# A change to a kernel

A Trainium2 kernel in raw Bass. Each change is traced through the code before it is run; then its result is given, and at the end why.

## The inputs

From the reference program:

~~~python
D_MODEL = 1024
BATCH = 1
SEQ = 512
DEPTH = 2
HEAD_DIM = 64
D_MIX = D_MODEL
DN_HEADS = 6
DN_WIDTH = DN_HEADS * HEAD_DIM
FX_HEADS = 6
FX_WIDTH = FX_HEADS * HEAD_DIM
POOL_GROUPS = 4
POOL_WIDTH = D_MIX - DN_WIDTH - FX_WIDTH
POOL_GROUP_DIM = POOL_WIDTH // POOL_GROUPS
POOL_WINDOWS = (2, 4, 8, 16)
CONV_WIDTH = 4
DN_CHUNK = 64
FX_BLOCK = 128
D_FF = 2816
N_EXPERTS = 8
TOP_K = 2
D_FF_EXPERT = 1536
N_DENSE = (DEPTH + 1) // 2
N_MOE = DEPTH // 2
EPS = 1e-6
N_IN = 4 * DN_WIDTH + 2 * DN_HEADS + 3 * FX_WIDTH + FX_HEADS + POOL_WIDTH
F32 = jnp.float32
DEPTH_2 = 1
CHUNK = 64
N_MEM = 256
A_HEADS = 8
A_HEAD_DIM = 64
A_WIDTH = A_HEADS * A_HEAD_DIM
DECAY_LORA = 64
AAA_LORA = 64
GATE_LORA = 128
LNX_EPS = 64e-5
B_BLOCKS = 8
B_WIDTH = 512
B_BLOCK_DIM = B_WIDTH // B_BLOCKS
B_CONV = 4
LRU_C = 8.0
X_HEADS = 4
X_HEAD_DIM = D_MODEL // X_HEADS
FFN_CONV = 3
NORM_EPS = 1e-6
RWKV_COLS = 3 * A_WIDTH + DECAY_LORA + AAA_LORA + GATE_LORA
_drawn_inputs = setup_inputs
def setup_inputs(seed=0):
    out = dict(first_inputs(seed))
    for name, value in second_inputs(seed + 1).items():
        if name != "x":
            out[name + "_2"] = value
    return out
def setup_inputs(seed=0):
    import zlib
    import numpy as np
    out = dict(_drawn_inputs(seed))
    spreads = {}
    factors = {'fx_qnorm': 3.849,
     'fx_knorm': 3.444,
     'b_in_2': 2.725,
     'k_k_2': 8.0,
     'k_a_2': 3.254,
     'lnx_g_2': 4.09,
     'lnx_b_2': 8.0,
     'conv_b_b_2': 3.892,
     'b_rg_a_2': 8.0,
     'b_rg_x_2': 8.0,
     'norm_x_g_2': 8.0,
     'norm_mem_g_2': 7.849,
     'ffn_conv_b_2': 33.618,
     'norm_ffn_g_2': 8.0}
    for name, (base, spread) in spreads.items():
        noise = np.random.default_rng([zlib.crc32(name.encode()), seed]).standard_normal(out[name].shape)
        drawn = base * np.exp(spread * noise) if base else spread * noise
        out[name] = __import__('jax').numpy.asarray(drawn.astype(out[name].dtype))
    for name, factor in factors.items():
        out[name] = (out[name] * factor).astype(out[name].dtype)
    return out
~~~

## The kernel

This version passes the check below. Parts that the changes do not touch are left out, as marked.

~~~python
import math
from contextlib import ExitStack
import concourse.bass as bass
from concourse import mybir
F32 = mybir.dt.float32
F32R = mybir.dt.float32r
ALU = mybir.AluOpType
ACT = mybir.ActivationFunctionType
AX = mybir.AxisListType
P = 128
T = 512
D = 1024
DT = D // P
TT = T // P
# ... lines 15 to 18 left out
BANK = 512
SLOT = 3 * DT * P
EARLY, EARLY_AT = DT // 2 * 3 * P, 223_200
class Machine:
# ... lines 23 to 26 left out
        self.all_banks = None
        self.free_sems, self.cleared_sems = [], []
    def name(self, what):
        self.phases += 1
        return f"{what}_{self.phases}"
# ... lines 32 to 37 stand in the diff
        self.m, self.nc, self.what, self.sems, self.tensors = m, m.nc, m.name(what), [], 0
    def sb(self, name, shape, dt=F32):
        self.tensors += 1
        return self.enter_context(self.nc.sbuf_tensor(f"{self.what}_{self.tensors}_{name}", shape, dt))
    def banks(self):
        return self.m.all_banks
    def sem(self, name):
        s = self.m.free_sems.pop() if self.m.free_sems else self.nc.alloc_semaphore(f"{name}_{self.what}_{len(self.sems)}")
# ... lines 46 to 64 left out
    rows, i = [], m.ins
# ... lines 66 to 90 left out
def setup_phase(m, persist):
# ... lines 92 to 96 left out
    m.ident = persist.sb("ident", [P, P])
    m.ones = persist.sb("ones", [P, P])
# ... lines 99 to 108 left out
    with Phase(m, "setup") as ph:
        stage = ph.sb("stage", [P, stages, P])
        xs, rows = ph.sb("xs", [P, TT, D]), ph.sb("rows", [P, 3 * P])
        ps = ph.banks()
# ... lines 113 to 128 left out
        def _(pool):
            pool.memset(stage[:, :, :], 0.0).then_inc(zeroed, 1)
            pool.memset(m.ident[:, :], 0.0).then_inc(const, 1)
            pool.memset(m.ones[:, :], 1.0).then_inc(const, 1)
# ... lines 133 to 138 left out
            pool.affine_select(out=m.ident[:, :], in_=m.ident[:, :], compare_op=ALU.not_equal, fill=1.0, base=0,
# ... lines 140 to 151 left out
        def _(pe):
            pe.wait_ge(const, 7)
            for t in range(TT):
                pe.wait_ge(x_landed[t], 16)
                for k in range(DT):
                    last = pe.transpose(ps[:, k, t * P:(t + 1) * P], xs[:, t, k * P:(k + 1) * P], m.ident[:, :])
# ... lines 158 to 160 left out
            for s in range(stages):
                pe.wait_ge(copied_odd if s % 2 else copied_even, s // 2 + 1)
                pe.transpose(ps[:, s, 0:P], stage[:, s, :], m.ident[:, :]).then_inc(turned, 1)
# ... lines 164 to 181 left out
class Deferred:
    def __init__(self, m, ph, ps, x, gain, hi, lo, n=T, full=None, rstd=None, keep=None):
# ... lines 184 to 229 left out
    def sum_up(self, pe):
        if not self.known:
            pe.wait_ge(self.added_all, 1)
            pe.matmul(self.sums, self.m.ones[:, :], self.sq[:, 0, :], start=True, stop=True).then_inc(self.summed, 1)
# ... lines 234 to 251 left out
class Split:
    late = ()
    weights_ahead = False
    def __init__(self, ph, tiles, hi, lo):
        self.tiles, self.hi, self.lo = tiles, hi, lo
        self.rounded, self.done = ph.sem("y_rounded"), ph.sem("y_done")
# ... lines 258 to 261 left out
    def rounded_tile(self, pe, t):
        pe.wait_ge(self.rounded, t + 1)
    def roots(self, act, weights):
        for t, y in enumerate(self.tiles):
            if t in self.weights_before:
                weights(act, self.weights_before[t])
            act.activation(self.hi[:, t, :], y, ACT.Copy).then_inc(self.rounded, 1)
    def scale(self, dve, weights):
        for t, y in enumerate(self.tiles):
            if t in self.weights_before:
                weights(dve, self.weights_before[t])
            dve.wait_ge(self.rounded, t + 1)
# ... lines 274 to 288 left out
class LateSplit(Split):
    late = (0, 1, 2)
    order = (4, 5, 6, 7, 3)
    def __init__(self, ph, z, logs, hi, lo):
        self.z, self.logs, self.hi, self.lo = z, logs, hi, lo
        self.rooted, self.scaled, self.rounded, self.done = (ph.sem(f"z_{n}") for n in ("rooted", "scaled", "rounded", "done"))
# ... lines 295 to 301 left out
    def round_tiles(self, act):
        for t in self.late:
            act.wait_ge(self.scaled, t + 1)
            act.activation(self.hi[:, t, :], self.z[:, t, :], ACT.Copy).then_inc(self.rounded, 1)
    def rest_tiles(self, dve):
# ... lines 307 to 309 left out
        for t in self.late:
            dve.wait_ge(self.rounded, t + 1)
# ... lines 312 to 320 left out
class Early:
    def __init__(self, m, at):
        self.tile = m.nc.alloc_sbuf_tensor_at("early", [P, EARLY], F32, offset=at)
        self.landed, self.sent = m.nc.alloc_semaphore("early_landed"), 0
    def load(self, sp, sources):
        kt, width, at = sources[0].shape[1], sum(src.shape[2] for src in sources), 0
        for src in sources:
            sp.dma_start(self.view(kt, width)[:, :, at:at + src.shape[2]], src).then_inc(self.landed, 16)
# ... lines 329 to 335 left out
        self.dve, self.act, self.kt, self.n, self.loads = dve, act, kt, n, loads
        self.after, self.tiles_a_group = after, tiles_a_group
# ... lines 338 to 370 left out
def dense_phase(m, make_jobs, what="dense", first=None, then=None, slot_size=SLOT):
    nc = m.nc
    with Phase(m, what) as ph:
# ... lines 374 to 376 left out
        ps = ph.banks()
        landed = [[ph.sem(f"landed{s}{q}") for q in range(2)] for s in range(2)]
        first = first and first(ph, ps[:, 7:8])
        rounded, split, full, taken = (ph.sem(s) for s in ("rounded", "split", "full", "taken"))
# ... lines 381 to 424 left out
        def _(sp):
            for j, job in enumerate(jobs):
                def body(i, k, j=j, job=job):
                    slot, unit, _ = place(j, i, k)
                    sp.wait_ge(split, unit * 2 + 2)
                    sources = job.load(i * 2 + k)
                    assert len(sources) == sum(job.loads)
                    for q in range(2):
                        first = 0
                        if q == 0 and is_early(j, i, k):
                            sp.nop().then_inc(landed[slot][q], 16)
# ... lines 436 to 441 left out
            if then:
                sp.wait_ge(split, 5)
# ... lines 444 to 450 left out
        def walk(eng, split_group, empty, before, then, at_first, after_second, extra, opened=None):
# ... lines 452 to 500 left out
        def _(act):
            def round_unit(j, i, k, halves=(0, 1)):
                slot, unit, land = place(j, i, k)
                act.wait_ge(full, unit + 1)
                for q in halves:
# ... lines 506 to 508 left out
                    act.activation(jobs[j].view(w_hi[slot], q), raw_view(j, i, k, q), ACT.Copy).then_inc(rounded, 1)
# ... lines 510 to 518 left out
            def round_part(act, n):
                if n == 0:
                    act.wait_ge(m.early.landed, early_landed)
                act.activation(part_of(jobs[0].view(w_hi[0], 0), n), part_of(raw_view(0, 0, 0, 0), n), ACT.Copy
                               ).then_inc(rounded if n else part_rounded, 1)
# ... lines 524 to 529 left out
        def _(dve):
            dve.nop().then_inc(split, 4)
            dve.nop().then_inc(taken, 2)
            def rest_unit(j, i, k, halves=(0, 1)):
                slot, unit, _ = place(j, i, k)
                for q in halves:
                    dve.wait_ge(rounded, unit * 2 + (q + 1))
                    dve.tensor_tensor(jobs[j].view(w_lo[slot], q), raw_view(j, i, k, q), jobs[j].view(w_hi[slot], q).bitcast(F32),
                                      ALU.subtract).then_inc(split, 1)
# ... lines 539 to 549 left out
            def rest_part(dve, n):
                dve.wait_ge(rounded if n else part_rounded, 1)
                dve.tensor_tensor(part_of(jobs[0].view(w_lo[0], 0), n), part_of(raw_view(0, 0, 0, 0), n),
                                  part_of(jobs[0].view(w_hi[0], 0), n).bitcast(F32), ALU.subtract).then_inc(split if n else part_split, 1)
# ... lines 554 to 558 left out
        def _(pe):
            def open_tile(out, job, order):
# ... lines 561 to 563 left out
                def high(n):
                    t = order[n]
                    pe.wait_ge(part_rounded if t in parts[0] else rounded, 1)
# ... lines 567 to 569 left out
                def low_weight(n):
# ... lines 571 to 573 left out
                    else:
                        pe.wait_ge(split, 5)
# ... lines 576 to 602 left out
            pe.nop().then_inc(full, 2)
            if first:
                turn_identity(m, pe, ps[:, bank(0, 0), 0:P], 8)
            for j, job in enumerate(jobs):
                def body(i, k, j=j, job=job):
# ... lines 608 to 612 left out
                    for f in range(2 if job.by_rows else 0):
                        out = ps[:, bank(j, k) + f, 0:job.nf * P]
                        for t in range(job.kt):
                            q, at = t // job.heads, t % job.heads
                            if f == 0 and at == 0:
                                pe.wait_ge(split, unit * 2 + (q + 5))
# ... lines 619 to 629 left out
                    for tiles, f in [(tiles, f) for tiles in passes for f in range(job.nf)]:
# ... lines 631 to 637 left out
                        if opens and f == job.heads and tiles is passes[0]:
                            hi, lo, out = job.view(w_hi[0], 1), job.view(w_lo[0], 1), ps[:, bank(j, k) + f, 0:job.n]
                            pe.wait_ge(rounded, 2)
# ... lines 641 to 655 left out
                        for t in tiles:
# ... lines 657 to 663 left out
                            cols = slice(at * P, (at + 1) * P)
# ... lines 665 to 681 left out
def swiglu_jobs(m, ph, ps, buffers, norm, gate, up, down, ft, first):
    hid_hi, hid_lo, s, h = buffers
    scaled, silu_done, h_done, h_rounded = (ph.sem(n) for n in ("scaled", "silu_done", "h_done", "h_rounded"))
# ... lines 685 to 714 left out
    half = 11
# ... lines 716 to 725 left out
    m.before = persist.sb("before", [P, CH])
# ... lines 727 to 756 left out
        for half in halves:
# ... lines 758 to 760 left out
    for half in halves:
# ... lines 762 to 768 left out
        for half in halves:
# ... lines 770 to 776 left out
def chunk_phase(m, r):
# ... lines 778 to 780 left out
    with Phase(m, "chunk") as ph:
# ... lines 782 to 784 left out
        ps = ph.banks()
# ... lines 786 to 793 left out
        rows = lambda k: slice(k * HD, (k + 1) * HD)
        chunk = lambda t, half: slice(t * P + half * CH, t * P + (half + 1) * CH)
        cols = lambda p, k: slice(p * P + k * HD, p * P + (k + 1) * HD)
# ... lines 797 to 971 left out
def scan_and_read_phase(m, r, then):
# ... lines 973 to 977 left out
    with Phase(m, "scan") as ph:
        ps = ph.banks()
        u_full, u_new, s_full, s_dec, s_new, crossed, inside = (
# ... lines 981 to 983 left out
        rows = lambda k: slice(k * HD, (k + 1) * HD)
# ... lines 985 to 1098 left out
def turn_part(m, ph, ps, pairs, n=T, banks=8):
# ... lines 1100 to 1103 left out
        for k, (src, _, tile) in enumerate(tiles):
# ... lines 1105 to 1110 left out
        for k, (_, dst, tile) in enumerate(tiles):
# ... lines 1112 to 1134 left out
    return Job(groups, nf, load, hi if hi is not None else m.act_hi, lo if lo is not None else m.act_lo, dve, n=more.get("n", T))
def add_job(m, w, ps, nf=2):
# ... lines 1137 to 1149 left out
def woven_phase(m, what, make_groups, first, make_aside):
    nc = m.nc
    with Phase(m, what) as ph:
# ... lines 1153 to 1156 left out
        ps = ph.banks()
# ... lines 1158 to 1160 left out
        rounded, split, full, taken = (ph.sem(s) for s in ("rounded", "split", "full", "taken"))
# ... lines 1162 to 1168 left out
        bank = lambda g: 4 * (g % 2)
        early_landed = m.early.sent
        landed_by, total = [], [0, 0, 0]
        for h, (g, _) in enumerate(halves):
# ... lines 1173 to 1315 left out
        ph.sem(n) for n in ("tap", "conv", "silu", "squared", "summed", "logged", "rooted", "normed"))
    (fsquared, fsummed, flogged, frooted, fnormed) = (
        ph.sem(n) for n in ("fsquared", "fsummed", "flogged", "frooted", "fnormed"))
    g_act, g_dve, rows_done, spread, made, turned, kept = (
        ph.sem(n) for n in ("g_act", "g_dve", "rows_done", "spread", "made", "turned", "kept"))
# ... lines 1321 to 1377 left out
    def keep(act, n, dst, p, bank=7):
# ... lines 1379 to 1518 left out
        for rows, total in ((slice(0, HD), into), (slice(HD, P), src)):
# ... lines 1520 to 1597 left out
    def turn(pe, src, p, bank=7):
# ... lines 1599 to 1674 left out
        ph.sem(s) for s in ("v_turned", "v_kept", "even_copied", "even_own", "odd_own", "odd_keys"))
    scored, causal, topped, exped, inverse, normed, turned, kept, out_full, out_kept = (
        ph.sem(s) for s in ("scored", "causal", "topped", "exped", "inverse", "normed", "turned", "kept", "out_full", "out_kept"))
# ... lines 1678 to 1809 left out
def dn_core_phase(m, layer, r, fx, ready, then):
    nc = m.nc
    pairs, L = 3, 6
    with Phase(m, "core") as ph:
# ... lines 1814 to 1817 left out
        ps = ph.banks()
# ... lines 1819 to 1827 left out
        weighed, squared, summed, logged, rounded, split = (
            ph.sem(s) for s in ("weighed", "squared", "summed", "logged", "rounded", "split"))
# ... lines 1830 to 1832 left out
        rows = lambda k: slice(k * HD, (k + 1) * HD)
        chunk = lambda t, half: slice(t * P + half * CH, t * P + (half + 1) * CH)
        cols = lambda p, k: slice(p * P + k * HD, p * P + (k + 1) * HD)
# ... lines 1836 to 2027 left out
        def _(act):
# ... lines 2029 to 2051 left out
            for t, tile in reversed(list(enumerate(ready))):
                if t == 2:
                    act.wait_ge(attention.out_kept, attention.PAIRS)
                act.activation(m.act_hi[:, pairs + t, :], tile, ACT.Copy).then_inc(rounded, 1)
# ... lines 2056 to 2064 left out
            for p in range(pairs):
                act.wait_ge(summed, p + 1)
                act.wait_ge(weighed, p + 1)
                act.activation(r.y_t[:, p, :], ps[:, 4 + p, :], ACT.Ln, scale=1.0 / HD, bias=m.eps[:, 0:1]).then_inc(logged, 1)
        @block.vector
        def _(dve):
# ... lines 2071 to 2137 left out
            for n, (t, tile) in enumerate(reversed(list(enumerate(ready)))):
                dve.wait_ge(rounded, n + 1)
                dve.tensor_tensor(m.act_lo[:, pairs + t, :], tile, m.act_hi[:, pairs + t, :].bitcast(F32), ALU.subtract).then_inc(split, 1)
# ... lines 2141 to 2145 left out
            for p in range(pairs - 1):
                dve.wait_ge(y_kept, p + 1)
                dve.scalar_tensor_tensor(out=r.z_t[:, p, :], in0=r.y_t[:, p, :], scalar=col(m, f"dn_onorm_{layer}"), in1=r.z_t[:, p, :],
                                         op0=ALU.mult, op1=ALU.mult).then_inc(weighed, 1)
# ... lines 2150 to 2155 left out
            last.then_inc(weighed, 1)
def gate_sources(m, l, rows=slice(0, DT)):
# ... lines 2158 to 2184 left out
            r.last = s.sb("last", [P, 3, NCH])
# ... lines 2186 to 2216 left out
QUAD = P // 4
SLOTS = P + QUAD
ITEMS = (2 * T + EXPERTS * (SLOTS - 1)) // SLOTS
ITEM_COLS = 16
PICKED = 2 * P
ROUTE_AT = 181_248
class Route:
    EARLY = 6
    GAIN = "norm2_1"
    def __init__(self, m):
# ... lines 2227 to 2229 left out
        self.squared, self.added, self.weighted = (m.nc.alloc_semaphore(f"route_{n}") for n in ("squared", "added", "weighted"))
# ... lines 2231 to 2256 left out
def route_phase(m, route, x_tok, x_rows, place, lists, table, slots, spare, piece):
# ... lines 2258 to 2260 left out
    with Phase(m, "route") as ph:
# ... lines 2262 to 2278 left out
        mine, shift, before = (ph.sb(n, [P, N]) for n in ("mine", "shift", "before"))
        RUN, PROB, NTH, ONE = (slice(32 * q, 32 * q + E) for q in range(4))
        DEEP = 3 * 32 + E
        ps = ph.banks()
# ... lines 2283 to 2318 left out
        def _(act):
# ... lines 2320 to 2324 left out
            act.activation(no_root[:, 1:2], m.ones[:, 0:1], ACT.Exp)
# ... lines 2326 to 2346 left out
        def _(pe):
            def turn(n):
# ... lines 2349 to 2351 left out
                for k in range(4):
                    last = pe.transpose(ps[:, 2 + n % RING, k * P:(k + 1) * P], h[:, 4 * half + k, t * P:(t + 1) * P], m.ident[:, :])
# ... lines 2354 to 2364 left out
            for t in range(TT):
                of_tile = slice(t * QUAD, t * QUAD + E)
                last = pe.transpose(ps[:, 4 + t, 0:E], by_expert[of_tile, :], m.ident[of_tile, of_tile])
            last.then_inc(logits_full, 1)
            pe.wait_ge(route.added, DT - 1)
            for t in range(TT):
                last = pe.matmul(ps[:, 0, t:t + 1], acc[:, t * P:(t + 1) * P], m.ones[:, 0:1], start=True, stop=True)
# ... lines 2372 to 2376 left out
            turn_identity(m, pe, ps[:, 1, 0:P], TURNS[0])
            pe.wait_ge(v_done, STEPS["prob"])
            for b, src in ((0, chosen), (7, chosen), (1, prob)):
                for t in range(TT):
                    last = pe.transpose(ps[0:E, b, t * P:(t + 1) * P], src[:, t, :], m.ident[:, :])
# ... lines 2382 to 2389 left out
            turn_identity(m, pe, ps[:, 5, 0:P], TURNS[1])
# ... lines 2391 to 2397 left out
            pe.matmul(ps[0:1, 7, N:N + 1], m.ones[0:E, 0:1], tiles[0:E, :], start=True, stop=True).then_inc(made, 1)
        @block.vector
        def _(dve):
# ... lines 2401 to 2449 left out
            step(dve.tensor_tensor_scan(run[0:E, :], m.ones[0:E, 0:1].to_broadcast([E, T]), ps[0:E, 0, :], 0.0, ALU.mult, ALU.add))
# ... lines 2451 to 2455 left out
            step(dve.tensor_copy(lists[:, :, :, 0], own_i[:, :, :]))
            step(dve.tensor_copy(slots[:, 0:P], ints[:, :]))
            step(dve.tensor_copy(slots[:, P:PICKED].rearrange("p (c n) -> p c n", c=4), more_ints[:, :, :]))
# ... lines 2459 to 2471 left out
            step(dve.tensor_copy(lists[:, :, :, 1], result(1)))
            step(dve.scalar_tensor_tensor(out=lists[:, :, :, 2], in0=result(2), scalar=float(T), in1=lists[:, :, :, 0],
# ... lines 2474 to 2476 left out
def experts_phase(m, x_rows, y_rows, place, lists, table, slots, spare, piece, then):
    nc = m.nc
    PAIRS = 3
    A, B = 2 * PAIRS, 4
# ... lines 2481 to 2485 left out
        for half in group:
# ... lines 2487 to 2498 left out
    with Phase(m, "experts") as ph:
# ... lines 2500 to 2506 left out
        pick, slot_weight = ph.sb("pick", [P, TT, PICKED]), ph.sb("slot_weight", [P, 2])
        of_slot, row_of_slot = ph.sb("of_slot", [P, 2, 3]), ph.sb("row_of_slot", [P, 2], mybir.dt.uint32)
        way_back, way_of_slot = ph.sb("way_back", [P, 4]), ph.sb("way_of_slot", [P, 3], mybir.dt.uint32)
        xg_o, h_o, y_o = ph.sb("xg_o", [QUAD, D]), ph.sb("h_o", [P, P]), ph.sb("y_o", [P, 2, P])
        xo, ho = ph.sb("xo", [P, DT, QUAD]), ph.sb("ho", [P, 2 * A, QUAD])
        xg = ph.sb("xg", [P, D])
        xg_hi, xg_lo = ph.sb("xg_hi", [P, DT, P], F32R), ph.sb("xg_lo", [P, DT, P], F32R)
# ... lines 2514 to 2527 stand in the diff
        block = ph.enter_context(nc.Block())
        four = lambda bank: ps[:, bank, :].rearrange("p (a n) -> p a n", a=4)
        turned_o = lambda: ps[:, 5, 0:P].rearrange("p (c s) -> p c s", c=4)
        turned_x = lambda: ps[:, 3, 0:DT * QUAD].rearrange("p (k s) -> p k s", k=DT)
        lists_of = lambda: ps[:, 3, 0:6].rearrange("p (o c) -> p o c", o=2)
# ... lines 2533 to 2535 left out
        @block.sync
        def _(sp):
            def load(i, v, e):
                c = v % U
# ... lines 2540 to 2545 stand in the diff
                        sp.dma_start(dst[:, :, :, :], (gate, up)[c % 2][:, bass.ds(e, 1), rows, c // 2 * BANK:(c // 2 + 1) * BANK]
                                     ).then_inc(landed[ring], 16)
                    else:
                        half, part = down_units[c - A]
                        dst = raw[ring][:, 0:SLOT_B // 2].rearrange("p (o k n) -> p o k n", o=1, k=3)
                        rows = slice(3 * q, 3 * q + 3)
                        sp.dma_start(dst[:, :, :, :],
# ... lines 2553 to 2559 stand in the diff
                for v in range(1, A):
                    load(i, v, e)
                e = expert()
                for v in range(A, U):
                    load(i, v, e)
                load(i, U, sp.value_load(table[0:1, 1:][:, bass.ds(i, 1)], min_val=0, max_val=EXPERTS - 1))
# ... lines 2566 to 2571 left out
            sp.wait_ge(raw_used, n * HALVES + 14)
            load_back(0)
            sp.wait_ge(all_sent, 1)
            load_back(1)
            m.early.load(sp, then)
        def landed_by(i, half):
            before = sum(ring_of(g) == ring_of(half) for g in range(half))
            return i * (16 * USES[ring_of(half)]) + 16 * (before + 1)
# ... lines 2580 to 2592 stand in the diff
                pool.wait_ge(y_kept_second, n + 2)
                pool.sem_inc(y_asked, 1)
                pool.indirect_dma_start(y_rows[:, :], bass.IndirectOffsetOnAxis(ap=way_of_slot[:, 0:1], axis=0), y[:, :], None
                                        ).then_inc(y_landed, 16)
                pool.wait_ge(yo_kept, n * 2 + 4)
                pool.sem_inc(y_asked, 1)
                for half in range(2):
                    pool.indirect_dma_start(pieces, bass.IndirectOffsetOnAxis(ap=way_of_slot[:, 1 + half:2 + half], axis=0), y_o[:, half, :], None
                                            ).then_inc(y_landed, 16)
                pool.wait_ge(y_landed, n * 48 + 48)
                pool.sem_inc(y_free, 1)
# ... lines 2604 to 2607 left out
            pool.sem_inc(all_sent, 1)
        @block.scalar
        def _(act):
            def round_half(i, v, q):
                n = halves(v)
                ring = ring_of(2 * v + q)
                act.wait_ge(landed[ring], landed_by(i, 2 * v + q))
                if q == 0:
                    act.wait_ge(used, i * U + (v + 1))
                s = slice(q * n, (q + 1) * n)
# ... lines 2618 to 2631 stand in the diff
                    if v < A and v % 2 == 0:
# ... lines 2633 to 2638 stand in the diff
                    if v in (2, 4, 6):
                        j = v // 2 - 1
                        act.wait_ge(h_turned, i * PAIRS + (j + 2))
                        act.activation(ht_hi[:, 4 * j:4 * j + 4, :], four(2 + j % 2), ACT.Copy).then_inc(ht_rounded, 1)
                        act.activation(ho[:, 4 * j:4 * j + 4, :], turned_o(), ACT.Copy).then_inc(ho_done, 1)
                    if v == U - 2:
                        round_gathered(i + 1)
                        act.wait_ge(weighed, i + 1)
                        act.wait_ge(y_free, i + 1)
                        act.wait_ge(used, i * U + (U + 1))
                        act.activation(y[:, 0:BANK], ps[:, 6, :], ACT.Copy, scale=slot_weight[:, 0:1]).then_inc(y_kept_first, 1)
                act.wait_ge(raw_used, i * HALVES + (HALVES + 2 * (U - 1)))
                act.activation(y_o[:, 0, :], ps[:, 4, 0:P], ACT.Copy, scale=slot_weight[:, 1:2]).then_inc(yo_kept, 1)
        @block.vector
        def _(dve):
            def rest_half(i, v, q):
                n = halves(v)
                s = slice(q * n, (q + 1) * n)
# ... lines 2657 to 2672 stand in the diff
            dve.nop().then_inc(h_done, 1)
            dve.nop().then_inc(ht_done, 2)
            dve.nop().then_inc(y_kept_first, 1)
# ... lines 2676 to 2687 stand in the diff
                        dve.wait_ge(silu_o_done, i * PAIRS + v // 2)
                        dve.wait_ge(raw_used, i * HALVES + (HALVES + 2 * v))
                        dve.tensor_tensor(h_o[:, :], h_o[:, :], ps[:, 5, 0:P], ALU.mult).then_inc(h_done, 1)
# ... lines 2691 to 2697 stand in the diff
                        dve.tensor_copy(slot_weight[:, :], of_slot[:, :, 1]).then_inc(weighed, 1)
                        picks(bass.ds(i + 1, 1))
                    if v == 3:
                        dve.scalar_tensor_tensor(out=way_back[:, 0:2], in0=of_slot[:, :, 2], scalar=0.0, in1=spare[:, :],
                                                 op0=ALU.is_equal, op1=ALU.mult).then_inc(way_step, 1)
                        dve.wait_ge(way_step, i * 3 + 1)
                        dve.tensor_tensor(way_back[:, 0:2], way_back[:, 0:2], of_slot[:, :, 2], ALU.add).then_inc(way_step, 1)
                        dve.wait_ge(way_step, i * 3 + 2)
                        dve.scalar_tensor_tensor(out=way_back[:, 2:4], in0=way_back[:, 1:2].to_broadcast([P, 2]), scalar=float(DT),
                                                 in1=piece[:, :], op0=ALU.mult, op1=ALU.add).then_inc(way_step, 1)
                        dve.wait_ge(way_step, i * 3 + 3)
                        dve.wait_ge(y_free, i + 1)
# ... lines 2710 to 2716 stand in the diff
                        dve.wait_ge(used, i * U + (v + 3))
                        dve.wait_ge(silu_done, i * PAIRS + (j + 2))
                        dve.tensor_tensor(h[:, :], h[:, :], ps[:, 1, :], ALU.mult)
                    if v in (2, 4, 6):
                        j = v // 2 - 1
                        dve.wait_ge(ht_rounded, i * PAIRS + (j + 1))
                        dve.tensor_tensor(ht_lo[:, 4 * j:4 * j + 4, :], four(2 + j % 2), ht_hi[:, 4 * j:4 * j + 4, :].bitcast(F32),
                                          ALU.subtract).then_inc(ht_done, 1)
                    if v == U - 2:
                        rest_gathered(i + 1)
                dve.wait_ge(used, i * U + (U + 2))
                dve.tensor_scalar(y[:, BANK:D], ps[:, 7, :], slot_weight[:, 0:1], None, ALU.mult).then_inc(y_kept_second, 1)
                dve.wait_ge(raw_used, i * HALVES + (HALVES + 2 * U))
                dve.tensor_scalar(y_o[:, 1, :], ps[:, 5, 0:P], slot_weight[:, 1:2], None, ALU.mult).then_inc(yo_kept, 1)
            for n in range(2 * TT):
                t = n % TT
                cols = slice(t * P, (t + 1) * P)
# ... lines 2734 to 2736 left out
                dve.tensor_tensor(m.xT[:, :, cols], m.xT[:, :, cols], ps[:, 2 * t:2 * t + 2, :].rearrange("p b (d n) -> p (b d) n", n=P),
                                  ALU.add).then_inc(tile_added, 1)
        @block.tensor
        def _(pe):
# ... lines 2741 to 2773 stand in the diff
                def rest_of_slots(v, x, first, begin, end):
                    kt = DT if v < A else 6
                    bank = 4 + (v % 2 if v < A else down_units[v - A][0])
                    for k in range(kt):
                        q, at = k // (kt // 2), k % (kt // 2) * BANK
                        for c in range(4):
                            last = pe.matmul(ps[c * QUAD:(c + 1) * QUAD, bank, 0:P], x[:, first + k, :],
                                             raw[ring_of(2 * v + q)][:, at + c * P:at + (c + 1) * P],
                                             start=begin and k == 0, stop=end and k == kt - 1, skip_group_check=True)
                        if at == (kt // 2 - 1) * BANK:
                            last.then_inc(raw_used, 1)
                def place_in(v):
                    if v < A:
                        return 0, True, True
                    part = down_units[v - A][1]
                    return 6 * part, part == 0, part == 1
                for v in range(U):
# ... lines 2791 to 2798 stand in the diff
                    else:
                        half, part = down_units[v - A]
                        if part == 0:
                            pe.wait_ge(y_kept_second if half else y_kept_first, i + 1)
                            pe.wait_ge(ht_done, i * PAIRS + 4)
                        else:
# ... lines 2805 to 2810 stand in the diff
                        pe.matmul(out, lhs[1][:, first + k, :], w_hi[slot][:, cols], start=begin and k == 0, stop=False)
# ... lines 2812 to 2818 stand in the diff
                        pe.wait_ge(ho_done, i * PAIRS + v // 2)
                    if v % 2:
                        for w in (v - 1, v):
                            rest_of_slots(w, xo if v < A else ho, *place_in(w))
                    if v == 2:
                        list_slots(i + 1)
                    if v in (2, 4, 6):
                        turn(v // 2 - 1)
# ... lines 2827 to 2833 stand in the diff
                        pe.wait_ge(yo_kept, n * 2 + 2)
                    if not c and t == TT - 1:
                        pe.wait_ge(y_kept_first, n + 1)
                        pe.wait_ge(y_kept_second, n + 1)
# ... lines 2838 to 2840 left out
                    for d in range(DT):
                        last = pe.transpose(ps[:, 2 * t + d // 4, (d % 4) * P:(d % 4 + 1) * P], rows_in[c][t][:, d * P:(d + 1) * P], m.ident[:, :])
                    last.then_inc(tile_turned, 1)
def moe_phase(m, route, then):
    x_rows = m.nc.dram_tensor("x_rows", [T, D], F32).ap()
    y_rows = m.nc.dram_tensor("y_rows", [3 * T, D], F32).ap()
    with Phase(m, "moe") as s:
        place, lists = s.sb("place", [P, TT, ITEM_COLS]), s.sb("lists", [P, TT, ITEM_COLS, 3])
        table, slots = s.sb("table", [1, ITEM_COLS + 1], mybir.dt.int32), s.sb("slots", [P, PICKED])
        spare, piece = s.sb("spare", [P, 2]), s.sb("piece", [P, 2])
        with Phase(m, "moe2") as s2:
            x_tok = s2.sb("x_tok", [P, TT, D])
            route_phase(m, route, x_tok, x_rows, place, lists, table, slots, spare, piece)
        experts_phase(m, x_rows, y_rows, place, lists, table, slots, spare, piece, then)
class SideTiles:
    def __init__(self, m, gain, rstd, weights, rows, at):
        place = lambda name, shape, offset: m.nc.alloc_sbuf_tensor_at(m.name(name), shape, F32, offset=offset)
        self.m, self.gain, self.rstd, self.weights, self.rows = m, gain, rstd, weights, rows
# ... lines 2859 to 2863 left out
        self.landed, self.stored = ([m.nc.alloc_semaphore(f"{n}{q}") for q in range(2)] for n in ("side_landed", "side_stored"))
        self.weighted, self.full, self.kept, self.scaled = (
            m.nc.alloc_semaphore(n) for n in ("side_weighted", "side_full", "side_kept", "side_scaled"))
# ... lines 2867 to 2876 left out
    def tensor(self, pe, ps, n, steps=range(DT)):
# ... lines 2878 to 2895 left out
def rg_part(m, ph, ps, px, py, hi, lo, rg_w, gx, mult, lora_kept):
# ... lines 2897 to 2902 left out
        ph.sem(s) for s in ("gelu", "out", "landed", "conv", "lam_a", "lam_v", "full", "sig", "v_done", "a_done"))
# ... lines 2904 to 2907 left out
    bank = lambda n: n % 6
# ... lines 2909 to 2918 left out
        for half in (slice(0, HD), slice(HD, P)):
            pe.matmul(ps[half, bank(n), :], w[half, j, :], xb[half, j, :], start=True, stop=True).then_inc(full, 1)
    def scalar(act, keep, keys):
# ... lines 2922 to 2926 left out
        act.activation(lam[:, :], lam[:, :], ACT.Ln, bias=m.ones[:, 0:1]).then_inc(lam_a, 1)
# ... lines 2928 to 2942 left out
        act.activation(px[:, :, :], mult[:, :, :], ACT.Ln, bias=m.ones[:, 0:1]).then_inc(a_done, 1)
# ... lines 2944 to 3030 left out
        ps = ph.banks()
# ... lines 3032 to 3082 left out
class LoraWeights:
    def __init__(self, m, at):
# ... lines 3085 to 3087 left out
        self.landed = m.nc.alloc_semaphore("lora_landed")
# ... lines 3089 to 3093 left out
def lora_part(m, ph, ps, rw, ld, a, g, lora):
# ... lines 3095 to 3098 left out
    def tensor(pe):
        pe.wait_ge(lora.landed, 48)
        for n in range(12):
            q, j = place(n)
            cols = slice(j * P, (j + 1) * P)
# ... lines 3104 to 3136 left out
        self.m, self.r, self.k, self.a, self.kk, self.b, self.rows = m, rw[:, 0:4], rw[:, 4:8], a, kk, b, bonus_rows
# ... lines 3138 to 3208 left out
        before = chunks(e[:, :, :])[:, :, :, 0:CH - 1].rearrange("p j c t -> p (j c) t")
# ... lines 3210 to 3222 left out
        ps = ph.banks()
# ... lines 3224 to 3263 left out
def rw_out_part(m, ph, ps, y, v, bonus, g, sq, hi, lo, rows, mem_hi, mem_lo, scratch):
    N = 4
    lnx_eps, mem_sum = ph.sb("lnx_eps", [P, 1]), ph.sb("mem_sum", [P, 2])
    (added, summed, centred, squared, logged, rooted, normed, shifted, gated, rounded, lo_done, weighed, eps_done) = (
        ph.sem(f"out_{s}") for s in ("added", "summed", "centred", "squared", "logged", "rooted", "normed", "shifted", "gated", "rounded",
                                     "lo_done", "weighed", "eps_done"))
    mem_landed, mem_squared, mem_logged, mem_rooted, mem_scaled, mem_turned, mem_rounded, mem_done = (
        ph.sem(f"mem_{s}") for s in ("landed", "squared", "logged", "rooted", "scaled", "turned", "rounded", "done"))
    bank = lambda j: ps[:, ASIDE_BANKS[j], :]
# ... lines 3273 to 3276 left out
    def gpsimd(pool):
        pool.memset(lnx_eps[:, :], 64e-5).then_inc(eps_done, 1)
        pool.wait_ge(added, N)
        for j in range(N):
            pool.tensor_tensor(v[:, j, :], v[:, j, :], bonus[:, j, :], ALU.mult).then_inc(weighed, 1)
# ... lines 3282 to 3303 left out
    def scalar(act, job, group):
# ... lines 3305 to 3316 left out
        if (job, group) == (0, 1):
            for j in range(N):
                act.wait_ge(gated, j + 1)
                act.activation(hi[:, j, :], y[:, j, :], ACT.Copy).then_inc(rounded, 1)
# ... lines 3321 to 3337 left out
    def vector(dve, job, group):
# ... lines 3339 to 3343 left out
        if (job, group) == (0, 1):
# ... lines 3345 to 3348 left out
            for j in range(N):
                dve.wait_ge(weighed, j + 1)
# ... lines 3351 to 3356 left out
        if (job, group) == (0, 2):
            for j in range(N):
                dve.wait_ge(rounded, j + 1)
# ... lines 3360 to 3368 left out
def bias_job(m, ph, ps, norm, w, first, groups, nf, dst, name, bias0):
# ... lines 3370 to 3375 left out
    def act_tile(eng, g, f):
        c = g * nf + (m.columns[name] + bias0 + f)
        x = dst[:, bass.ds(g * nf + f, 1), :]
        eng.activation(x, x, ACT.Identity, bias=m.params[:, bass.ds(c, 1)]).then_inc(biased, 1)
# ... lines 3380 to 3399 left out
            all_rows = s.sb("rows", [P, RW + 4 + 4 + 8, T])
# ... lines 3401 to 3437 left out
            r.last = s.sb("last", [P, 4, NCH])
# ... lines 3439 to 3530 left out
        ps = ph.banks()
# ... lines 3532 to 3654 left out
    half = 11
# ... lines 3656 to 3687 left out
class LastNorm:
    def __init__(self, m, gain):
# ... lines 3690 to 3692 left out
        self.squared, self.weighted, self.added = (m.nc.alloc_semaphore(f"last_{n}") for n in ("squared", "weighted", "added"))
# ... lines 3694 to 3709 left out
def final_phase(m, x, last):
    nc = m.nc
    sq, h = last.sq, last.h
    with Phase(m, "final") as ph:
        root_tok = ph.sb("root_tok", [P, TT])
        rows = ph.sb("rows", [P, TT, D])
        ps = ph.banks()
# ... lines 3717 to 3720 left out
        cols = lambda half: slice(half * BANK, (half + 1) * BANK)
# ... lines 3722 to 3778 left out
        m.all_banks = keep.enter_context(m.nc.psum_tensor("psum", [P, 8, BANK], F32))
# ... lines 3780 to 3786 left out
        last = LastNorm(m, "norm_final_g")
# ... lines 3788 to 3802 left out
~~~

## The check

Each version is built for the chip and then run in the instruction-level simulator with its race detector on. The run must end, and the outputs must be finite and agree with the reference within bounds. A version can fail by a data race, a semaphore race, a deadlock, NaN or inf, wrong values, a read of memory that it has not written, or a refusal by the build. The simulator fills memory that was never written with NaN and refuses most reads of bytes that still belong to an earlier tile. The race detector takes semaphore waits and drains, with what follows from them, as order. Queue order serves between TensorE's matmuls and transposes, except in the row-tile case below; on another engine it does not order a compute instruction's write after an earlier compute instruction's read, whatever the distance. It also counts as data races, when nothing orders them, two engines on one PSUM bank and 32-partition quadrant, reads included; two matmuls from different row tiles of one tiling mode into one bank and quadrant; and two Pool instructions in which different Q7 cores both read or both write the same 16 partitions, the cores being counted from each operand's start partition. A wait on an engine's compute instruction covers its earlier compute instructions. Most reads of SBUF or PSUM bytes last written under another tensor's name are refused, padding included.

## Change 1, to the kernel above

~~~diff
--- before.py
+++ after.py
@@ -32,6 +32,12 @@
 def turn_identity(m, pe, out, n):
     for _ in range(n):
         pe.transpose(out, m.ident[:, :], m.ident[:, :])
+def identity_quarters(m, pe, straight, crossed, n):
+    half = P // 2
+    for k in range(n):
+        rows, cols = slice(k % 2 * half, (k % 2 + 1) * half), slice(k // 2 % 2 * half, (k // 2 % 2 + 1) * half)
+        out = straight if rows == cols else crossed
+        pe.matmul(out[cols, 0:half], m.ident[rows, rows], m.ident[rows, rows], start=True, stop=True)
 class Phase(ExitStack):
     def __init__(self, m, what):
         super().__init__()
@@ -2514,14 +2520,15 @@
         h = ph.sb("h", [P, BANK])
         ht_hi, ht_lo = ph.sb("ht_hi", [P, 2 * A, P], F32R), ph.sb("ht_lo", [P, 2 * A, P], F32R)
         y = ph.sb("y", [P, D])
+        of_table = ph.sb("of_table", [P, 1])
         ps = ph.banks()
         landed = [ph.sem(f"landed{s}") for s in range(RING)]
-        (rounded, split, used, raw_used, picked, listed, list_kept, rows_asked, xg_turned, xg_rounded, xg_done, weighed, way_step, way_made,
+        (rounded, split, used, raw_used, picked, listed, list_kept, rows_asked, xg_turned, xg_rounded, xg_done, xo_turned, xo_done, weighed, way_step, way_made,
          yo_kept, silu_done, silu_o_done, h_done, h_turned, ht_rounded, ht_done, ho_done, y_kept_first, y_kept_second, y_asked, y_free, all_sent, tile_turned, tile_added) = (
             ph.sem(s) for s in ("rounded", "split", "used", "raw_used", "picked", "listed", "list_kept", "rows_asked", "xg_turned", "xg_rounded",
-                                "xg_done", "weighed", "way_step", "way_made", "yo_kept", "silu_done", "silu_o_done", "h_done", "h_turned", "ht_rounded", "ht_done", "ho_done",
+                                "xg_done", "xo_turned", "xo_done", "weighed", "way_step", "way_made", "yo_kept", "silu_done", "silu_o_done", "h_done", "h_turned", "ht_rounded", "ht_done", "ho_done",
                                 "y_kept_first", "y_kept_second", "y_asked", "y_free", "all_sent", "tile_turned", "tile_added"))
-        rows_landed, y_landed = (nc.alloc_semaphore(f"{n}_{ph.what}") for n in ("rows_landed", "y_landed"))
+        rows_landed, xo_landed, y_landed = (nc.alloc_semaphore(f"{n}_{ph.what}") for n in ("rows_landed", "xo_landed", "y_landed"))
         back_landed = [[ph.sem(f"back_landed{c}{t}") for t in range(TT)] for c in range(2)]
         rows_in = [[raw[ring][:, :].rearrange("p (t n) -> p t n", t=2)[:, t, :] for ring in rings for t in range(2)]
                    for rings in ((ring_of(12), ring_of(13)), (ring_of(15), ring_of(16)))]
@@ -2540,6 +2547,8 @@
                 for q in range(2):
                     ring = ring_of(2 * v + q)
                     sp.wait_ge(raw_used, i * HALVES + (HALVES + last_use(2 * v + q) + 1))
+                    if (v, q) == (1, 1):
+                        sp.wait_ge(rows_landed, i * 16 + 16)
                     if c < A:
                         dst = raw[ring][:, :].rearrange("p (o k n) -> p o k n", o=1, k=DT // 2)
                         rows = slice(q * (DT // 2), (q + 1) * (DT // 2))
@@ -2553,7 +2562,6 @@
                                      down[:, bass.ds(e, 1), part, rows, half * BANK:(half + 1) * BANK]).then_inc(landed[ring], 16)
             first = sp.value_load(table[0:1, 0:1], min_val=0, max_val=EXPERTS - 1)
             load(0, 0, first)
-            sp.wait_ge(rows_landed, 2 * 16)
             with sp.Fori(0, items(sp)) as i:
                 expert = lambda: sp.value_load(table[0:1, bass.ds(i, 1)], min_val=0, max_val=EXPERTS - 1)
                 e = expert()
@@ -2580,13 +2588,17 @@
         @block.gpsimd
         def _(pool):
             def fetch(n):
-                pool.wait_ge(list_kept, n * 2 + 2)
-                pool.wait_ge(xg_turned, n * 3 + 3)
+                pool.wait_ge(list_kept, 2 if isinstance(n, int) else n * 2 + 4)
+                pool.wait_ge(xg_turned, n * 2 + 2)
                 pool.sem_inc(rows_asked, 1)
                 pool.indirect_dma_start(xg[:, :], None, x_rows[:, :], bass.IndirectOffsetOnAxis(ap=row_of_slot[:, 0:1], axis=0)
                                         ).then_inc(rows_landed, 16)
+                if isinstance(n, int):
+                    pool.wait_ge(list_kept, 4)
+                pool.wait_ge(xo_turned, n + 1)
+                pool.sem_inc(rows_asked, 1)
                 pool.indirect_dma_start(xg_o[:, :], None, x_rows[:, :], bass.IndirectOffsetOnAxis(ap=row_of_slot[0:QUAD, 1:2], axis=0)
-                                        ).then_inc(rows_landed, 16)
+                                        ).then_inc(xo_landed, 16)
             def send(n):
                 pool.wait_ge(way_made, n + 1)
                 pool.wait_ge(y_kept_first, n + 2)
@@ -2618,14 +2630,13 @@
                 act.activation(w_hi[v % 2][:, s], raw[ring][:, 0:n], ACT.Copy).then_inc(rounded, 1)
             def round_gathered(n):
                 for b in range(2):
-                    act.wait_ge(xg_turned, n * 3 + (b + 4))
+                    act.wait_ge(xg_turned, n * 2 + (b + 3))
                     act.activation(xg_hi[:, 4 * b:4 * b + 4, :], four(b), ACT.Copy).then_inc(xg_rounded, 1)
-                act.wait_ge(xg_turned, n * 3 + 6)
-                act.activation(xo[:, :, :], turned_x(), ACT.Copy).then_inc(xg_done, 1)
             round_half(0, 0, 0)
             round_half(0, 0, 1)
             round_gathered(0)
             with act.Fori(0, items(act)) as i:
+                act.activation(of_table[:, :], m.ones[:, 0:1], ACT.Silu)
                 for v in range(U):
                     round_half(i, v + 1, 0)
                     round_half(i, v + 1, 1)
@@ -2633,6 +2644,9 @@
                         act.wait_ge(used, i * U + (v + 3))
                         act.wait_ge(h_turned, i * PAIRS + (v // 2 + 1))
                         act.activation(h[:, :], ps[:, 0, :], ACT.Silu).then_inc(silu_done, 1)
+                    if v == 0:
+                        act.wait_ge(xo_turned, i + 2)
+                        act.activation(xo[:, :, :], turned_x(), ACT.Copy).then_inc(xo_done, 1)
                     if v < A and v % 2:
                         act.wait_ge(raw_used, i * HALVES + (HALVES + 2 * v))
                         act.activation(h_o[:, :], ps[:, 4, 0:P], ACT.Silu).then_inc(silu_o_done, 1)
@@ -2657,16 +2671,21 @@
                 dve.wait_ge(rounded, i * (2 * U) + (2 * v + q + 1))
                 dve.tensor_tensor(w_lo[v % 2][:, s], raw[ring_of(2 * v + q)][:, 0:n], w_hi[v % 2][:, s].bitcast(F32),
                                   ALU.subtract).then_inc(split, 1)
-            def rest_gathered(n):
-                for b in range(2):
+            def rest_gathered(n, banks=(0, 1)):
+                for b in banks:
                     dve.wait_ge(xg_rounded, n * 2 + (b + 1))
                     dve.tensor_tensor(xg_lo[:, 4 * b:4 * b + 4, :], four(b), xg_hi[:, 4 * b:4 * b + 4, :].bitcast(F32),
                                       ALU.subtract).then_inc(xg_done, 1)
             def picks(column):
                 for t in range(TT):
                     dve.tensor_scalar(pick[:, t, :], slots[:, :], place[:, t, column], None, ALU.is_equal).then_inc(picked, 1)
+            def keep_first_list():
+                for o in range(2):
+                    dve.wait_ge(listed, o + 1)
+                    dve.tensor_copy(row_of_slot[:, o:o + 1], lists_of()[:, o, 0:1]).then_inc(list_kept, 1)
+                    dve.tensor_copy(of_slot[:, o, :], lists_of()[:, o, :]).then_inc(list_kept, 1)
             def keep_list(n):
-                dve.wait_ge(listed, n + 1)
+                dve.wait_ge(listed, n + 2)
                 dve.tensor_copy(of_slot[:, :, :], lists_of()).then_inc(list_kept, 1)
                 dve.tensor_copy(row_of_slot[:, :], lists_of()[:, :, 0]).then_inc(list_kept, 1)
             dve.nop().then_inc(split, 4)
@@ -2676,12 +2695,14 @@
             dve.nop().then_inc(y_kept_second, 1)
             dve.nop().then_inc(yo_kept, 2)
             dve.nop().then_inc(y_free, 1)
-            dve.nop().then_inc(xg_turned, 3)
+            dve.nop().then_inc(xg_turned, 2)
+            dve.nop().then_inc(xo_turned, 1)
             picks(slice(0, 1))
-            keep_list(0)
+            keep_first_list()
             rest_half(0, 0, 0)
+            rest_gathered(0, (0,))
             rest_half(0, 0, 1)
-            rest_gathered(0)
+            rest_gathered(0, (1,))
             with dve.Fori(0, items(dve)) as i:
                 for v in range(U):
                     if v in (2, 4, 6):
@@ -2691,7 +2712,7 @@
                     rest_half(i, v + 1, 0)
                     rest_half(i, v + 1, 1)
                     if v == 0:
-                        dve.wait_ge(list_kept, i * 2 + 2)
+                        dve.wait_ge(list_kept, i * 2 + 4)
                         dve.wait_ge(y_kept_second, i + 1)
                         dve.wait_ge(y_kept_first, i + 1)
                         dve.wait_ge(yo_kept, i * 2 + 2)
@@ -2710,7 +2731,8 @@
                         dve.tensor_copy(way_of_slot[:, 1:3], way_back[:, 2:4])
                         dve.tensor_copy(way_of_slot[:, 0:1], way_back[:, 0:1]).then_inc(way_made, 1)
                         dve.wait_ge(weighed, i + 1)
-                        dve.wait_ge(rows_landed, i * 32 + 32)
+                        dve.wait_ge(rows_landed, i * 16 + 16)
+                        dve.wait_ge(xo_landed, i * 16 + 16)
                         keep_list(i + 1)
                     if v < A and v % 2:
                         j = v // 2
@@ -2741,33 +2763,37 @@
             def list_slots(n):
                 pe.wait_ge(picked, n * TT + TT)
                 for t in range(TT):
-                    pe.matmul(ps[:, 3, 0:3], pick[:, t, 0:P], lists[:, t, bass.ds(n, 1), :], start=t == 0, stop=t == TT - 1)
+                    last = pe.matmul(ps[:, 3, 0:3], pick[:, t, 0:P], lists[:, t, bass.ds(n, 1), :], start=t == 0, stop=t == TT - 1)
+                if isinstance(n, int):
+                    last.then_inc(listed, 1)
                 for t in range(TT):
                     last = pe.matmul(ps[:, 3, 3:6], pick[:, t, P:PICKED], lists[:, t, bass.ds(n, 1), :], start=t == 0, stop=t == TT - 1)
                 last.then_inc(listed, 1)
             def turn_rows(n):
-                pe.wait_ge(rows_landed, n * 32 + 32)
+                pe.wait_ge(rows_landed, n * 16 + 16)
                 for b in range(2):
                     for d in range(4 * b, 4 * b + 4):
                         last = pe.transpose(ps[:, b, (d % 4) * P:(d % 4 + 1) * P], xg[:, d * P:(d + 1) * P], m.ident[:, :])
                     last.then_inc(xg_turned, 1)
+            def turn_rest():
                 for d in range(DT):
                     last = pe.transpose(ps[:, 3, d * QUAD:(d + 1) * QUAD], xg_o[:, d * P:(d + 1) * P], m.ident[0:QUAD, 0:QUAD])
-                last.then_inc(xg_turned, 1)
+                last.then_inc(xo_turned, 1)
             pe.nop().then_inc(used, 2)
             pe.nop().then_inc(raw_used, HALVES)
             pe.nop().then_inc(h_turned, 1)
             pe.nop().then_inc(silu_done, 1)
             turn_identity(m, pe, ps[:, 7, 0:P], 6)
             list_slots(0)
-            turn_identity(m, pe, ps[:, 7, 0:P], 56)
+            identity_quarters(m, pe, ps[:, 7, 0:P], ps[:, 6, 0:P], 24)
+            turn_identity(m, pe, ps[:, 7, 0:P], 16)
             turn_rows(0)
             with pe.Fori(0, items(pe)) as i:
                 def turn(j):
                     pe.wait_ge(h_done, i * PAIRS + (j + 2))
                     pe.wait_ge(ht_done, i * PAIRS + (j + 1))
                     if j == 1:
-                        pe.wait_ge(list_kept, i * 2 + 4)
+                        pe.wait_ge(list_kept, i * 2 + 6)
                     for a in range(4):
                         pe.transpose(ps[:, 2 + j % 2, a * P:(a + 1) * P], h[:, a * P:(a + 1) * P], m.ident[:, :])
                     pe.transpose(ps[:, 5, 0:P], h_o[:, :], m.ident[:, :]).then_inc(h_turned, 1)
@@ -2791,8 +2817,6 @@
                     slot = v % 2
                     kt = DT if v < A else 6
                     first, begin, end = place_in(v)
-                    if v == 0:
-                        pe.wait_ge(xg_done, i * 3 + 3)
                     if v < A:
                         pe.wait_ge(h_done if v % 2 else silu_done, i * PAIRS + (v // 2 + 1))
                         out, lhs = ps[:, v % 2, :], (xg_hi, xg_lo)
@@ -2805,6 +2829,10 @@
                             pe.wait_ge(ht_done, i * PAIRS + PAIRS + 2)
                         out, lhs = ps[:, 6 + half, :], (ht_hi, ht_lo)
                     for k in range(kt):
+                        if v == 0 and k % 4 == 0:
+                            pe.wait_ge(xg_done, i * 2 + (k // 4 + 1))
+                        if v == 0 and k == kt - 1:
+                            pe.wait_ge(xo_landed, i * 16 + 16)
                         if k % (kt // 2) == 0:
                             pe.wait_ge(split, i * (2 * U) + (2 * v + k // (kt // 2) + 5))
                         cols = slice(k * BANK, (k + 1) * BANK)
@@ -2812,7 +2840,10 @@
                         pe.matmul(out, lhs[0][:, first + k, :], w_lo[slot][:, cols], start=False, stop=False)
                         last = pe.matmul(out, lhs[0][:, first + k, :], w_hi[slot][:, cols], start=False, stop=end and k == kt - 1)
                     last.then_inc(used, 1)
+                    if v == 0:
+                        turn_rest()
                     if v == 1:
+                        pe.wait_ge(xo_done, i + 1)
                         pe.wait_ge(yo_kept, i * 2 + 2)
                     if v in (3, 5, 7):
                         pe.wait_ge(silu_o_done, i * PAIRS + v // 2)
@@ -2827,7 +2858,8 @@
                     if v == A + 1:
                         turn_rows(i + 1)
             n = items(pe)
-            pe.wait_ge(xg_done, n * 3 + 3)
+            pe.wait_ge(xg_done, n * 2 + 2)
+            pe.wait_ge(xo_landed, n * 16 + 16)
             for c in range(2):
                 for t in range(TT):
                     if not c and t == TT - 2:
~~~

### Trace

1. The hunks in order.
- New `identity_quarters`: 64×64 matmuls on `m.ident[rows, rows]` into `straight` or `crossed`.
- New tile `of_table` [P,1]; semaphores `xo_turned`, `xo_done`, `xo_landed`.
- SP: the wait on `rows_landed` moves into `load` at `(v, q) == (1, 1)`, value `i*16+16`.
- Pool `fetch`: the two gathers get separate semaphores and waits.
- ScalarE: the `xo` copy out of bank 3 moves to `v == 0`; a Silu into `of_table` opens each trip.
- VectorE: `rest_gathered` by bank, `keep_first_list`, new counts for `listed`, `list_kept`, `xg_turned`.
- PE: an extra `listed` increment for item 0, `turn_rest` (bank 3) after `v == 0`, `identity_quarters` into banks 7 and 6, new waits on `xg_done`, `xo_landed`, `xo_done`.

2. `list_slots(0)` against `keep_first_list`. Here `n` is the int 0, so the increments fall as follows.
- Four matmuls write `ps[:, 3, 0:3]`; the last carries `listed` to 1.
- Four matmuls write `ps[:, 3, 3:6]`; the last carries `listed` to 2. No wait stands between the two groups.
- VectorE, `o = 0`: `dve.wait_ge(listed, o + 1)` waits for 1, then copies `lists_of()[:, 0, 0:1]` and `lists_of()[:, 0, :]`.
- `lists_of` is `ps[:, 3, 0:6]` split with `o=2`, so `o = 0` is columns 0:3 of bank 3 on all 128 partitions.

Does anything keep these two reads apart from the second matmul group? The stationary operand `pick[:, t, P:PICKED]` has 128 columns, so the second group writes bank 3 on all four quadrants. VectorE has observed only `listed >= 1`, which covers the first group. PE's only wait in `list_slots` is `pe.wait_ge(picked, n * TT + TT)`, ahead of both groups. `picked` reaches 4 from `picks(slice(0, 1))`, which precedes `keep_first_list` on VectorE. That wait therefore says nothing about the later copies.

3. Do disjoint columns save it? The reads touch columns 0:3 and the writes columns 3:6. The Trainium skill, "PSUM — Partial Sum Buffer", states that two engines on one bank and quadrant collide even at different columns, and that the guard has to go by bank and quadrant. The check counts the same pair as a race. The old `keep_list(0)` waited for the single increment after both groups; the new `o = 0` wait comes one group too early. The pair is unordered in both directions on every schedule: a data race on bank 3.

4. `identity_quarters`, `n = 24`, `half = 64`.
- k=0: rows 0:64, cols 0:64, writes bank 7, partitions 0:64.
- k=1: rows 64:128, cols 0:64, writes bank 6, partitions 0:64.
- k=2: rows 0:64, cols 64:128, writes bank 6, partitions 64:128.
- k=3: rows 64:128, cols 64:128, writes bank 7, partitions 64:128.

Do two row tiles meet in one bank and quadrant? Each bank half always receives the same row tile, and the pattern repeats every four. The neighbouring `turn_identity` calls into bank 7 use the full 128 array, another tiling mode, so queue order covers them. Both operands are fp32 in SBUF and start on the same partition, and the output starts at 0 or 64. `m.ident` is written in setup. Bank 6 is next used by a group with `start=begin and k == 0`, later on the same queue. Closed.

5. `list_kept`. `keep_first_list` gives 4 increments and each `keep_list` gives 2.
- `fetch(0)` waits for 2 (column 0 of `row_of_slot`, the first copy) and then 4 (column 1, the third copy).
- In the loop, `fetch(n)` waits `n*2+4`: 6 for n=1, the value after `keep_list(1)`.
- VectorE `i*2+4` gives 4 at i=0 and 6 at i=1. PE `i*2+6` gives 6 at i=0, after `keep_list(1)`.

These counts agree. The calls of `fetch` are left out, so the value of `n` passed there is not checked.

6. `listed`. It is 2 after item 0. `list_slots(i + 1)` has a register `n` and adds 1. `keep_list(n)` waits `n + 2`: 3 for n=1, 4 for n=2. The later lists are read only after both groups, so the fault of step 2 is confined to item 0.

7. `xg_turned` starts at 2 and gains 2 per `turn_rows`. ScalarE waits `n*2+b+3`, which is 3 and 4 for n=0, and 5 and 6 for n=1. Pool waits `n*2+2`, so `fetch(1)` needs 4, the end of `turn_rows(0)`, before `xg` is overwritten. `xg_done` now gains 2 per item. PE waits `i*2+1` at k=0 and `i*2+2` at k=4, and `n*2+2` at the tail. All match.

8. `turn_rest` in trip i writes bank 3, columns 0:256.
- It reads `xg_o` after `pe.wait_ge(xo_landed, i * 16 + 16)`.
- In trip 0 the earlier readers of bank 3 are the first list copies. The `xg_o` gather waits `list_kept >= 4`, so `xo_landed` carries that order.
- In later trips the earlier readers are the `ht_hi` and `ht_lo` instructions of `j = 1`, covered by PE's `ht_done` waits in the down units of trip i−1.
- ScalarE waits `xo_turned >= i + 2`: the start value 1 plus one per trip.
- PE waits `xo_done >= i + 1` at `v == 1`, ahead of `rest_of_slots` and of `list_slots(i + 1)` into bank 3.
- The write of `xo` follows the previous trip's matmul reads of it, since `xo_turned` comes from a later PE instruction.
- `fetch(n)` waits `xo_turned >= n + 1`: 2 for n=1, after `turn_rest` of trip 0.

No cycle appears: `fetch(i)` completes without anything from trip i's `v == 0` matmuls.

9. `of_table`. ScalarE writes it once per trip and nothing reads it. `m.ones` is set in setup. Between two writes ScalarE waits on PE semaphores such as `used`, which follow from `rounded` increments of later ScalarE instructions. That orders write after write. The tile adds 4 bytes per partition before padding; the total cannot be formed from the printed lines.

10. SP. `load(i, 1, e)` waits `rows_landed >= i*16+16` at q=1. `fetch(i)` needs `keep_list(i)` from trip i−1, whose loads SP has already issued, so the wait can be met. One gather per item increments `rows_landed` by 16, and the next gather is held behind `xg_turned`, so two are never in flight on that semaphore. `xo_landed` is held the same way by `xo_turned`. VectorE waits for both before `keep_list` overwrites `row_of_slot`.

11. Weighing. The semaphore counts agree in every trip traced, and the new matmuls keep their row tiles apart. One fault is certain on every schedule: the `o = 0` copies out of bank 3 after `listed >= 1`, unordered with the matmuls into `ps[:, 3, 3:6]`. It is met at the opening of the experts phase, before the item loop. A refusal by the build over space or semaphores would come earlier, but no printed line shows one. The run is expected to fail with a PSUM bank data race.

Verdict before the run: it fails with a data race (chance of passing: 5 in 100).

### Result

The version failed with a data race.

~~~text
PsumBankConflict: PSUM bank conflict (core 0): DVE READ(psum) and the earlier PE WRITE(psum) both use PSUM bank 3, partitions 0-31, and nothing orders them: the earlier instruction is PE instruction #6078 and engine DVE is only synchronized with PE instructions through #6074.
Prior Instruction I-11533 :  PE Matmult out=[dt.float32@psum_set+1539:[[4096, 128], [1, 3]]] in=[dt.float32@moe_20_2_lists_set+144:[[192, 128], [1, 3]], dt.float32@experts_23_12_pick_set+896:[[1024, 128], [1, 128]]] start_tensor_calc=False stop_tensor_calc=True tile_size=(128, 128) tile_position=(0, 0)  update:S[rooted_proj_6_24]++1
Current Instruction I-11256 : DVE TensorCopy wait:S[rooted_proj_6_24]>=1 out=[dt.uint32@experts_23_15_row_of_slot_set:[[2, 128], [1, 1]]] in=[dt.float32@psum_set+1536:[[4096, 128], [1, 1]]]  update:S[logged_proj_6_23]++1
~~~

## Trying a fix

Step 2 found it: the message's DVE TensorCopy waits for count 1, which reaches PE #6074, while PE #6078 closes the group at psum+1539, bank 3. A repair must order those copies before the second group; a PE wait for `list_kept` 2 keeps the early first list.

~~~diff
--- before.py
+++ after.py
@@ -2767,4 +2767,5 @@
                 if isinstance(n, int):
                     last.then_inc(listed, 1)
+                    pe.wait_ge(list_kept, 2)
                 for t in range(TT):
                     last = pe.matmul(ps[:, 3, 3:6], pick[:, t, P:PICKED], lists[:, t, bass.ds(n, 1), :], start=t == 0, stop=t == TT - 1)
~~~

The second group now starts after both `o = 0` copies, and the `o = 1` copies still wait for `listed` 2, so bank 3 changes hands in order. No cycle arises: the copies that bring `list_kept` to 2 need only the first group. Only the integer call gains a wait, and no count changes. The remaining risk is a fault hidden behind this one, such as in left-out `fetch` calls or the SP waits. Chance of passing: 86 in 100.

The patched version passed the check.

The run confirms that with `pe.wait_ge(list_kept, 2)` between item 0's two groups the check finds no fault; the patched version was not run on a chip. The patch cures the race by ordering the accesses. It gives up the overlap of the second group with the first copies. The try says that a repair must order the copies before the second group; the opposite order would do as well. Waiting for `listed` 2 before both copies in `keep_first_list` would also order them, but would delay the first list copies until both groups are done.

## Why change 1 failed

The rule that decides the case comes from the Trainium skill, "PSUM — Partial Sum Buffer": two engines on one bank and quadrant collide even at disjoint columns. The second group also stands in the kernel before the change, where `keep_list(0)` waited on the only increment, after both groups. On a chip, wherever the copies overlap the matmuls, that page gives a collision error and mostly wrong reads, here of gather indices (not run).

The trace in hindsight. Steps 2 and 3 decided it, and both hold. Step 8's order on bank 3 needs from the left-out lines only that `fetch` is called for item 0: at n = 0 the `list_kept` waits reach 4 before the `xg_o` gather whether n is an int or a register, and for later trips both printed `ht_done` waits of the down units, `i * PAIRS + 4` and `i * PAIRS + PAIRS + 2`, cover `j = 1` in any order of `down_units`. Step 10 assumed where `fetch(i)` is called. The run reached the simulator, which settles step 11's doubt about a refusal over space or semaphores. The patched version keeps the lines of steps 4 to 10 and adds one PE wait on `list_kept`, so those closures hold under the check; on a chip they are not run.

To carry over. When a change signals part of a PSUM result early so that another engine can start reading, check which bank and quadrants the remaining matmuls write. Different columns of the same bank and quadrant do not separate the two engines.
